# A change to a kernel

A Trainium2 kernel in raw Bass. Each change is traced through the code before it is run; then its result is given, and at the end why.

## The inputs

From the reference program:

~~~python
D_MODEL = 1024
BATCH = 1
SEQ = 512
DEPTH = 1
MIX_WIDTH = D_MODEL
MLSTM_WIDTH = D_MODEL // 2
MLSTM_HEADS = 4
MLSTM_HEAD_DIM = MLSTM_WIDTH // MLSTM_HEADS
CHUNK = 64
CONV_WIDTH = 4
POOL_WIDTH = MIX_WIDTH - MLSTM_WIDTH
POOL_WINDOWS = (2, 4, 8, 16)
POOL_GROUP = POOL_WIDTH // len(POOL_WINDOWS)
N_IN = 4 * MLSTM_WIDTH + 2 * MLSTM_HEADS + POOL_WIDTH
MEM_LEN = 256
XATTN_HEADS = 4
XATTN_HEAD_DIM = D_MODEL // XATTN_HEADS
N_EXPERTS = 16
N_GROUPS = 4
EXPERTS_PER_GROUP = N_EXPERTS // N_GROUPS
TOP_K = 2
D_EXPERT = D_MODEL // 4
MOE_BLOCK = 128
DEEPNORM_ALPHA = (2 * DEPTH) ** 0.25
DEEPNORM_BETA = (8 * DEPTH) ** -0.25
LN_EPS = 1e-5
GRID_W = 64
CTX_LEN = 256
N_MIXERS = 3
HY_ORDER = 2
HY_FILTER_WIDTH = 64
HY_EMB_DIM = 33
HY_INNER_MLPS = 2
HY_DECAY_TARGET = 1e-2
HY_SHORT_DECAY_PCT = 0.3
HY_LONG_DECAY_PCT = 1.5
RW_HEAD_DIM = 64
RW_HEADS = D_MODEL // RW_HEAD_DIM
RW_DECAY_LORA = max(32, int(round(1.8 * D_MODEL ** 0.5 / 32)) * 32)
RW_GN_EPS = 64e-5
def setup_inputs(seed=0):
    out = dict(first_inputs(seed))
    for name, value in second_inputs(seed + 1).items():
        if name != "x":
            out[name + "_2"] = value
    return out
def setup_inputs(seed=0):
    import zlib
    import numpy as np
    out = dict(_drawn_inputs(seed))
    spreads = {}
    factors = {'b_i': 64.0,
     'head_norm_g': 4.231,
     'router_bias': 2.877,
     'ln_moe_b': 2.857,
     'hy_b_in_2': 3.639,
     'hy_conv_b_2': 3.456,
     'hy_f_b1_2': 2.795,
     'hy_f_freq_2': 8.0,
     'hy_b_out_2': 3.732,
     'pool_scale': 3.311}
    for name, (base, spread) in spreads.items():
        noise = np.random.default_rng([zlib.crc32(name.encode()), seed]).standard_normal(out[name].shape)
        drawn = base * np.exp(spread * noise) if base else spread * noise
        out[name] = __import__('jax').numpy.asarray(drawn.astype(out[name].dtype))
    for name, factor in factors.items():
        out[name] = (out[name] * factor).astype(out[name].dtype)
    return out
~~~

## The kernel

This version passes the check below. Parts that the changes do not touch are left out, as marked.

~~~python
from contextlib import ExitStack
import numpy as np
import concourse.bass as bass
from concourse import mybir
P = 128
D = 1024
KD = D // P
S = 512
ST = S // P
MEM = 256
HEADS = 4
DH = 128
# ... lines 13 to 26 left out
UNIT = 2048
COLS = UNIT // KD
RING = 5
# ... lines 30 to 32 left out
WHOLE = 12
# ... lines 34 to 39 left out
ALU = mybir.AluOpType
ACT = mybir.ActivationFunctionType
AX = mybir.AxisListType.X
STREAM = [("mod", 24), ("in", 10), ("mix", 4), ("xkv", 8), ("xq", 4), ("xo", 4), ("hyin", 12), ("hyout", 4)]
BASE = {}
_n = 0
for _name, _units in STREAM:
    BASE[_name] = _n
    _n += _units
UNITS = _n
HIGH = 4
MOE1_UNITS = 6 * PAIRS - 3
HYOUT_SLOT = [5, 0, 1, 4]
BY_SLOTS = [(0, 1), (4, 3)]
BACK_SLOT = 2
TURN = {name: BASE[name] - BASE["in"] for name, _ in STREAM[1:]}
HYIN_END = TURN["hyin"] + 12
IN_ORDER = (0, 1, 2, 3, 4, 5, 8, 9, 6, 7)
MOD_EARLY = 16
MOD_SUMS = 4
SPECTRUM_AT = [(2 * f + 1, 2 * f + 2) for f in range(6)] + [(13, 13), (14, 15)]
def starting_at(p):
    return [f for f, at in enumerate(SPECTRUM_AT) if at[0] == p]
def ending_at(p):
    return [f for f, at in enumerate(SPECTRUM_AT) if at[1] == p]
HY_FIRST = 3
def split_slot(n):
# ... lines 67 to 72 stand in the diff
    return 1 if p == PAIRS - 1 else 2
ROWS_BACK = 156
PADS = 3
ROOT_ROWS = ROWS_BACK + 2 * ST + 3 * KD + KD
TURN_OF = [0, 1, 12, 2, 8, 3, 13, 4, 9, 5, 14, 6, 10, 7, 11, 15]
FIRST_SPILL = min(p for p in range(PAIRS) if TURN_OF[p] >= NE // 2)
def first_up(p):
    return 0 if p == 0 else 6 * p - 2
VECS = [("conv", 32), ("head_g", 4), ("pool_scale", 4), ("ln_mix_g", 8), ("ln_mix_b", 8), ("ln_x_g", 8),
        ("ln_x_b", 8), ("ln_moe_g", 8), ("ln_moe_b", 8), ("mod_b", 48), ("ln_g2", 16), ("ln_b2", 16),
        ("hy_b_in", 24), ("hy_conv_w", 72), ("hy_conv_b", 24), ("hy_f_bias", 16), ("hy_b_out", 8), ("c", 8)]
VAT = {}
_n = 0
for _name, _units in VECS:
    VAT[_name] = _n
    _n += _units
NVEC = _n
TWO_PI = 6.283185307179586
PI_HI = 6.28125
PI_LO = TWO_PI - PI_HI
ROUND = 12582912.0
PI_IN = 3.1415925
QUARTERS = 4
QC = D // QUARTERS
CHUNKS = 2 * QUARTERS
HALF = S // 2
def folded_tables():
# ... lines 100 to 148 left out
class Count:
# ... lines 150 to 154 left out
    def inc(self, ins, by=1):
        ins.then_inc(self.sem, by)
        self.n += by
# ... lines 158 to 168 left out
def build(nc, ins, out):
    with ExitStack() as ctx:
# ... lines 171 to 179 left out
        ring = under("ring", [P, WHOLE, UNIT])
        w_low = [part(f"weights_low{r}", [P, UNIT]) for r in range(RING + 1)]
        w_high = [part(f"weights_high{r}", [P, UNIT]) for r in range(HIGH)]
# ... lines 183 to 217 left out
        tiny = sb("tiny", [P, 4, 8])
# ... lines 219 to 232 left out
        mod_in.append(ring[:, RING, :].rearrange("p (k n) -> p k n", k=KD))
# ... lines 234 to 256 left out
        k_out = ring[:, RING1, :].rearrange("p (a j n) -> p a j n", a=2, j=4)
        fw3 = ring[:, RING1 + 1, :]
        window = [ring[:, RING1 + 2, 1024 * b:1024 * b + 1024].rearrange("p (k n) -> p k n", k=ST) for b in range(2)]
# ... lines 260 to 295 left out
        picked = [ring[:, 0:2, :].rearrange("p a (t n) -> p (a t) n", n=D), region(4, 0, ST, D)]
# ... lines 297 to 307 left out
        pos_late, pos_early = [ring[:, RING + 1 - h, :].rearrange("p (k n) -> p k n", n=S // 2) for h in range(2)]
# ... lines 309 to 313 left out
        back_table = ring[:, BACK_SLOT, :].rearrange("p (m k n) -> p m k n", m=4, k=2)
        folded = [ring[:, 9, 1024 * b:1024 * b + 1024].rearrange("p (m a n) -> p m a n", m=2, a=2) for b in range(2)]
        zf_first = w_high[(HYIN_END - 4) % HIGH]
# ... lines 317 to 323 left out
        by_kc = [ring[:, BY_SLOTS[b][0], :].rearrange("p (j a n) -> p j a n", j=4, a=2) for b in range(2)]
        by_ks = [ring[:, BY_SLOTS[b][1], :].rearrange("p (j a n) -> p j a n", j=4, a=2) for b in range(2)]
        k_in = [ring[:, 6 + b, :].rearrange("p (a j n) -> p a j n", a=2, j=4) for b in range(2)]
# ... lines 327 to 344 left out
        def two_units(r):
            return ring[:, r:r + 2, :].rearrange("p a n -> p (a n)")
# ... lines 347 to 364 left out
        ln_stat = scratch[:, :, 0:P]
# ... lines 366 to 369 left out
        s_used = sem("units_used")
# ... lines 371 to 413 left out
        s_rstd = sem("rstd")
# ... lines 415 to 419 left out
        s_lnc = sem("ln_centred")
# ... lines 421 to 471 left out
        def _(sp):
            used = Count(s_used)
            turn = [0]
            arrived = s_arrived
            def load(src, columns=WIDE, held=None):
                slots = len(arrived)
                slot_ = turn[0] % slots
                if used.i is not None or turn[0] >= slots:
                    sp.wait_ge(s_used, used.at(1 - slots))
                dst = moe2_slot[slot_][:, 0:columns] if arrived is s_arrived2 else ring[:, slot_, :]
                if held is None:
                    sp.dma_start(dst, src).then_inc(arrived[slot_], 16)
                else:
                    sp.dma_start(dst, src, cond=held).then_inc(arrived[slot_], 16)
                used.n += 1
                turn[0] += 1
                return slot_
# ... lines 489 to 498 left out
            sp.dma_start(ring[:, 0, 0:half], ins["stream"][BASE["in"]][:, 0:half]).then_inc(s_first, 16)
            sp.dma_start(x[:, 2:4, :], ins["x"][:, 2:4, :]).then_inc(s_x[1], 16)
            sp.dma_start(ring[:, 0, half:UNIT], ins["stream"][BASE["in"]][:, half:UNIT]).then_inc(arrived[0], 16)
# ... lines 502 to 539 left out
            sp.wait_ge(s_used, used.at())
# ... lines 541 to 580 left out
            assert phase_a == TURN["hyin"] and phase_a % RING == 0
            last_up, last_down = MOE1_UNITS - 11, MOE1_UNITS - 7
            assert [(last_up + 2 + n) % RING1 for n in range(2)] == [HY_FIRST, HY_FIRST + 1]
            sp.wait_ge(s_used, TURN["hyin"] + last_up + 4)
            for u in range(2):
                sp.dma_start(ring[:, HY_FIRST + u, :], ins["stream"][BASE["hyin"] + u])\
# ... lines 587 to 590 left out
            sp.wait_ge(s_used, TURN["hyin"] + last_down + 2)
            sp.dma_start(pos_early, ins["pos"][:, :, S // 2:S]).then_inc(s_pos, 16)
            sp.wait_ge(s_used, used.at(-2))
# ... lines 594 to 597 left out
            for u in range(2, 12):
                load(ins["stream"][BASE["hyin"] + u])
# ... lines 600 to 602 left out
            def spectrum_in(i):
                order, q = i // QUARTERS, i % QUARTERS
                sp.dma_start(ring[:, 6 + i % 2, :].rearrange("p (r n) -> p r n", r=8),
                             ins["spectra"][2 * (q // 2) + order, :, :, QC * (q % 2):QC * (q % 2) + QC])\
                    .then_inc(s_kin[i % 2], 16)
            def hyout_in(u):
                sp.dma_start(ring[:, HYOUT_SLOT[u], :], ins["stream"][BASE["hyout"] + u]).then_inc(s_hyo[u], 16)
                used.n += 1
            sp.wait_ge(s_used, uses_through(HYIN_END - 2))
            sp.wait_ge(s_kst, 16 * CHUNKS)
            spectrum_in(0)
            sp.dma_start(ring[:, BACK_SLOT, :], back_const).then_inc(s_tab, 16)
            sp.wait_ge(s_used, uses_through(HYIN_END - 1))
# ... lines 616 to 627 left out
            with sp.Fori(0, NE // 2) as i:
                used.enter(i, 24)
                for name in ("w1", "w3"):
                    for k in range(KD // 2):
                        for e in range(2):
                            if name == "w1" and 2 * k + e in freed_by:
                                sp.wait_ge(s_used, uses_through(freed_by[2 * k + e]))
# ... lines 635 to 651 left out
        def _(pool):
# ... lines 653 to 716 left out
            for p in range(PAIRS):
                if p + 2 < PAIRS:
                    pool.wait_ge(s_used, TURN["hyin"] + first_up(p) + 1)
# ... lines 720 to 737 left out
            for i in range(CHUNKS):
# ... lines 739 to 744 left out
                pool.tensor_tensor(kc[:, :, 0, :], kc[:, :, 0, :], ks[:, :, 1, :], ALU.subtract).then_inc(s_k, 1)
# ... lines 746 to 752 left out
        def _(pe):
            bk_a = Banks(psum, [0, 1, 2, 3], s_ma, s_ea)
            bk_d = Banks(psum, [4, 5, 6, 7], s_md, s_ed)
            unit_no = Count(s_used)
# ... lines 757 to 763 left out
            def mm(o, lhs, rhs, start, stop, ends=None, tr=False):
# ... lines 765 to 768 left out
                if ends is not None:
                    ends.filled.inc(ins_)
# ... lines 771 to 779 left out
            def unit():
                slots = len(arrived)
                slot_ = turn[0] % slots
                turns = turn[0] // slots + 1
                v = 16 * turns if unit_no.i is None else unit_no.i * (16 * unit_no.per // slots) + 16 * turns
                pe.wait_ge(arrived[slot_], v)
                turn[0] += 1
                unit_no.n += 1
                return moe2_slot[slot_] if arrived is s_arrived2 else ring[:, slot_, :]
            def used():
                owed.append(s_used)
            def enter(i, rounds, per_units, per_a, per_d):
                unit_no.enter(i, per_units)
                bk_a.filled.enter(i, per_a)
                bk_d.filled.enter(i, per_d)
                return turn[0], rounds
            def leave(entry):
                t0, rounds = entry
                for c_ in (unit_no, bk_a.filled, bk_d.filled):
                    c_.leave(rounds)
                turn[0] = t0 + unit_no.per * rounds
            low_parts = Count(s_wlo)
            tiles_split = [0]
            def split_unit(wait=True):
                n, slot_ = low_parts.n, split_slot(low_parts.n)
                if wait:
                    pe.wait_ge(s_wlo, low_parts.at(1))
# ... lines 807 to 813 stand in the diff
                mm(o, lhs[1], rhs[0], False, stop, ends if stop else None)
            def project(units, high, low, b, n=S, fresh=0, halves=False, busy=0, then=lambda u: None,
                        ahead=lambda u, j: None):
                for u in range(units):
                    if u == 0 and fresh:
                        w = split_unit(not halves)
                        o = [begin(b), begin_next(b)]
                        keep_busy(o[0], busy)
                        for k in range(KD):
                            if halves and k == 0:
                                pe.wait_ge(s_fwlo, 1)
                            if halves and k == KD // 2:
                                pe.wait_ge(s_wlo, low_parts.n)
                            if k < fresh:
                                tiles_split[0] += 1
                                pe.wait_ge(s_flo, tiles_split[0])
                            for j in range(2):
                                at = slice(COLS * k + P * j, COLS * k + P * j + P)
                                product(o[j][:, 0:n], [w_[:, at] for w_ in w], [high[:, k, :], low[:, k, :]],
                                        k == 0, k == KD - 1, b)
                        used()
                        then(u)
                        continue
                    w = split_unit()
                    for j in range(COLS // P):
                        ahead(u, j)
                        o = begin(b)
# ... lines 841 to 867 left out
            ln_no = [0]
# ... lines 869 to 881 left out
            def along_rows(stat, ready=lambda: None, first=0):
                o = begin(bk_d)
                keep_busy(o, first)
                ready()
                for t in range(ST):
                    pick = ident[:, 32 * t:32 * t + 1].broadcast_to([P, P])
                    mm(o[:, P * t:P * t + P], pick, stat, True, True, bk_d if t == ST - 1 else None)
            def layer_norm(src, sq, ready, means=token_means):
                means(src, ready)
                read(bk_d)
                along_rows(ln_stat[:, 0, :])
                token_means(sq, lambda k: pe.wait_ge(s_lnq, KD * ln_no[0] + k + 1), 4, 1)
                ln_no[0] += 1
                along_rows(ln_stat[:, 1, :], lambda: pe.wait_ge(s_rstd, HEADS + ln_no[0]), 6)
# ... lines 896 to 1029 left out
            def after_values(u):
                if u == 0:
                    pe.wait_ge(s_rstd, HEADS + ln_no[0])
                    along_rows(ln_stat[:, 1, :])
# ... lines 1034 to 1037 left out
            along_rows(ln_stat[:, 0, :])
            project(4, mem_high, mem_low, bk_a, MEM, fresh=2)
            token_means(region(5), lambda k: pe.wait_ge(s_lnq, k + 1))
            ln_no[0] += 1
# ... lines 1042 to 1268 left out
                    for j in range(4):
                        n = 4 * half + j
                        mm(o[:, P * j:P * j + P], x_tok[:, t, P * n:P * n + P], ident[:], True, True,
                           bk_a if j == 3 else None, tr=True)
            def tile_sums(*sums):
                for k in range(KD):
                    for o, src, t in sums:
                        mm(o[32 * t:32 * t + 32, 0:P], mean_w[:, 0:32], src[:, k, P * t:P * t + P], k == 0,
                           k == KD - 1, bk_d if k == KD - 1 and t == ST - 1 else None)
            def means_of(t):
                if t < 2:
                    pe.wait_ge(s_px, t + 1)
                else:
                    pe.wait_ge(s_rowe, 2 * (t - 1))
                return means_o, x, t
            def squares_of(t):
                pe.wait_ge(s_lnq, KD * ln_no[0] + 2 * t + 2)
                return squares_o, region(2), t
            for t in range(ST - 1):
                rows_turned(t, begin_next(bk_d))
            means_o, squares_o = begin(bk_d), begin_next(bk_d)
            pe.wait_ge(s_ed, bk_d.filled.at(3 - len(bk_d.banks)))
            rows_turned(ST - 1, bk_d.bank(2))
            tile_sums(means_of(0), means_of(1))
            tile_sums(squares_of(0), means_of(2))
            tile_sums(squares_of(1), means_of(ST - 1))
            tile_sums(squares_of(2), squares_of(ST - 1))
# ... lines 1296 to 1302 stand in the diff
            bk_f = bk_d
            def fold_turned(i):
                pe.wait_ge(s_fold, i + 1)
                for a in range(2):
                    o = begin(bk_t)
                    for k in range(2):
                        for m in range(2):
                            mm(o[:, QC * k + P * m:QC * k + P * m + P], folded[i % 2][:, m, a, P * k:P * k + P],
                               ident[:], True, True, bk_t if k == 1 and m == 1 else None, tr=True)
            def forward(i):
                pe.wait_ge(s_te, 2 * i + 2)
                for j in range(4):
                    o = begin(bk_f)
                    odd, r = j // 2, j % 2
                    for cs in range(2):
                        part = odd ^ cs
                        for k in range(2):
                            product(o[:, QC * cs:QC * cs + QC],
                                    [f[:, 2 * cs + odd, k, P * r:P * r + P] for f in fold_table],
                                    [z[:, part, k, :] for z in z_parts(i)],
                                    k == 0, k == 1, bk_f if cs == 1 else None)
            def inverse(i):
                pe.wait_ge(s_k, 2 * i + 2)
                c, s_ = by_kc[i % 2], by_ks[i % 2]
                for m in range(2):
                    o = begin(bk_i)
                    for pq in range(2):
# ... lines 1330 to 1360 left out
            along_rows(ln_stat[:, 0, :])
            keep_busy(begin(bk_a), 4)
            sums = [begin(bk_d), begin_next(bk_d)]
            for k in range(KD + 1):
                if k < KD:
                    pe.wait_ge(s_lnc, KD * ln_no[0] + k + 1)
# ... lines 1367 to 1369 left out
                if k:
                    pe.wait_ge(s_lnq, KD * ln_no[0] + k)
# ... lines 1372 to 1374 left out
            ln_no[0] += 1
# ... lines 1376 to 1383 left out
            pe.wait_ge(s_rstd, HEADS + ln_no[0])
            for t in range(ST):
                pick = ident[:, 32 * t:32 * t + 1].broadcast_to([P, P])
                mm(o[:, P * t:P * t + P], pick, ln_stat[:, 1, :], True, True, bk_a if t == ST - 1 else None)
# ... lines 1388 to 1490 left out
            for k in range(KD + 1):
                for n, (src, done) in enumerate(((x, k), (region(3), k - 1))):
# ... lines 1493 to 1496 left out
                    else:
                        pe.wait_ge(s_lnq, KD * ln_no[0] + done + 1)
                    for t in range(ST):
                        last = done == KD - 1 and t == ST - 1
                        mm(stats[n][32 * t:32 * t + 32, 0:P], mean_w[:, 0:32], src[:, done, P * t:P * t + P],
                           done == 0, done == KD - 1, bk_a if last else None)
            ln_no[0] += 1
            along_rows(ln_stat[:, 0, :], lambda: pe.wait_ge(s_row, 4))
            along_rows(ln_stat[:, 1, :], lambda: pe.wait_ge(s_rstd, HEADS + ln_no[0] + 2), 9)
        @block.scalar
        def _(act):
            bk = Banks(psum, [0, 1, 2, 3], s_ma, s_ea)
            step = Count(s_astep)
            inv_var = [0]
            ln_no = [0]
            def take():
                act.wait_ge(s_ma, bk.filled.at(1))
                o = bk.bank()
                bk.filled.n += 1
                return o
            def empty(o, dst, func=ACT.Identity, **more):
                bk.emptied.inc(act.activation(dst, o, func, **more))
            def let_go(o):
                bk.emptied.inc(act.activation(tiny[0:1, 0, 7:8], o[0:1, 0:1], ACT.Copy))
            high_parts = Count(s_whi)
            def split(units=1):
                for _ in range(units):
                    n = high_parts.n
                    if n < HYIN_END:
                        act.wait_ge(s_arrived[split_slot(n)], 16 * (n // RING + 1))
# ... lines 1527 to 1534 stand in the diff
                for k in range(KD):
                    act.wait_ge(s_lnc, KD * ln_no[0] + k + 1)
                    act.activation(sq[:, k, :], cen[:, k, :], ACT.Square).then_inc(s_lnq, 1)
                act.activation(tiny[0:1, 0, 6:7], zero[0:1, :], ACT.Sqrt)
                yield
                rstd(ln_stat[:, 1, :], ln_stat[:, 1, :])
                yield
                scale_out(cen, gain, shift, dst, parted, then)
            def scale_out(cen, gain, shift, dst, parted=False, then=lambda k: None):
                for k in range(KD):
                    act.wait_ge(s_lnm, KD * ln_no[0] + k + 1)
                    act.activation(dst[:, k, :], cen[:, k, :], ACT.Identity, bias=shift(k), scale=gain(k))\
                       .then_inc(s_lno, 1)
                    if parted:
                        high(f_high[:, k, :], cen[:, k, :], ACT.Identity, bias=shift(k), scale=gain(k))
                    then(k)
                ln_no[0] += 1
            def rstd(dst, src):
                inv_var[0] += 1
                act.wait_ge(s_rv, inv_var[0])
                act.activation(dst, src, ACT.Sqrt).then_inc(s_rstd, 1)
            def whole(steps):
                for _ in steps:
                    pass
            def modulation(first):
                empty(take()[:, 0:4], modc[:, 2 * first:2 * first + 4])
            def modulation_products(u):
                b = modulation_slot(u)
                act.wait_ge(s_min[b], 16 * modulation_use(u))
                for k in range(KD):
                    ins_ = act.activation(mod_in[b][:, k], mod_in[b][:, k], ACT.Copy, scale=csil[:, k:k + 1])
# ... lines 1566 to 1568 left out
            act.activation(tiny[0:1, 0, 6:7], zero[0:1, :], ACT.Copy)
# ... lines 1570 to 1574 left out
            act.activation(w_high[0][:, 0:half], ring[:, 0, 0:half], ACT.Copy).then_inc(s_fwhi, 1)
# ... lines 1576 to 1579 left out
            high_parts.inc(act.activation(w_high[0][:, half:UNIT], ring[:, 0, half:UNIT], ACT.Copy))
# ... lines 1581 to 1605 left out
            def values_out(u, t):
# ... lines 1607 to 1609 left out
                bk.emptied.inc(ins_)
# ... lines 1611 to 1615 left out
            step.inc(act.activation(rows[2], rows[2], ACT.Exp, scale=-1.0))
# ... lines 1617 to 1770 left out
                                  y_last[CAP * n:CAP * n + CAP, 0:512]).then_inc(s_yst[p % 2], 16)
            def spectrum_out(f, odd):
                if f and not odd:
                    act.wait_ge(s_kst, 16 * f)
                for j in range(2 * odd, 2 * odd + 2):
                    empty(take().rearrange("p (a n) -> p a n", a=2), k_out[:, :, j, :])
                if odd and f + 1 < CHUNKS:
                    act.wait_ge(s_ea, bk.emptied.at())
                    q, order = f // 2, f % 2
                    act.dma_start(ins["spectra"][2 * (q // 2) + order, :, :, QC * (q % 2):QC * (q % 2) + QC],
                                  k_out.rearrange("p a j n -> p (a j) n")).then_inc(s_kst, 16)
            silu_of(0)
            for p in range(1, PAIRS - 1):
                if p == 1:
                    hidden_out(0)
                silu_of(p)
                for f in starting_at(p):
                    act.wait_ge(s_folds, 2 * f + 2)
                    act.activation(tap_parts[0], tap_fold, ACT.Copy).then_inc(s_tfh, 1)
                block_out(p - 1)
                hidden_out(p)
                for f, (first, second) in enumerate(SPECTRUM_AT):
                    for odd, at in enumerate((first, second)):
                        if at == p and p < PAIRS - 2:
                            spectrum_out(f, odd)
            silu_of(PAIRS - 1)
            act.wait_ge(s_used, TURN["hyin"] + MOE1_UNITS - 3)
# ... lines 1798 to 1803 stand in the diff
                o = take()
                if n == PADS - 1:
                    bk.emptied.inc(act.activation(tiny[0:1, 0, 7:8], o[0:1, 0:1], ACT.Copy), PADS)
            act.activation(tiny[0:1, 0, 6:7], zero[0:1, :], ACT.Sqrt)
            act.wait_ge(s_pos, 16)
            for k in range(KD):
                ins_ = act.activation(pos_early[:, k, :], pos_early[:, k, :], ACT.Identity, bias=vcol("ln_moe_b", k))
            ins_.then_inc(s_posb, 1)
            def normal_rows(t):
                over, shift = row_stat(t, 14), row_stat(t, 15)
                act.wait_ge(s_rowv, t + 1)
                step.inc(act.activation(over, over, ACT.Sqrt))
                act.wait_ge(s_astep, step.at())
                step.inc(act.activation(shift, shift, ACT.Copy, scale=over))
                act.wait_ge(s_astep, step.at())
                act.activation(x_tok[:, t, :], x_tok[:, t, :], ACT.Identity, bias=shift, scale=over).then_inc(s_rown, 1)
            def rows_out(t, half):
                o = take()
                for n in range(4):
                    k = 4 * half + n
                    ins_ = act.activation(x[:, k, P * t:P * t + P], o[:, P * n:P * n + P], ACT.Identity,
                                          bias=vcol("ln_moe_b", k), scale=vcol("ln_moe_g", k))
                return ins_
            def squares_of(t):
                for half in range(2):
                    if t >= 2:
                        act.wait_ge(s_rowe, 2 * (t - 2) + half + 1)
                    elif half == 0:
                        act.wait_ge(s_px, t + 1)
                    tiles = slice(4 * half, 4 * half + 4)
                    act.activation(region(2)[:, tiles, P * t:P * t + P], x[:, tiles, P * t:P * t + P], ACT.Square)\
                        .then_inc(s_lnq, 1)
            normal_rows(0)
            for t in range(2):
                normal_rows(t + 1)
                for half in range(2):
                    bk.emptied.inc(rows_out(t, half))
            normal_rows(ST - 1)
            bk.filled.n += 4
            f = CHUNKS - 1
            act.dma_start(ins["spectra"][2 * (f // 4) + f % 2, :, :, QC * (f // 2 % 2):QC * (f // 2 % 2) + QC],
                          k_out.rearrange("p a j n -> p (a j) n")).then_inc(s_kst, 16)
            squares_of(0)
            squares_of(1)
            squares_of(2)
            squares_of(ST - 1)
            bk.emptied.inc(act.activation(tiny[0:1, 0, 7:8], zero[0:1, :], ACT.Copy), 4)
# ... lines 1851 to 1857 stand in the diff
                    act.activation(z_parts(i)[0][:, a], psum[:, a, :].rearrange("p (k n) -> p k n", k=2), ACT.Copy)\
                        .then_inc(s_bhi, 1)
            for n in range(3 * KD):
                if n == 3 * KD - 1:
                    high_of_fold(0)
                o = take()
                if n >= 2:
                    act.wait_ge(s_uc, n - 1)
                empty(o, hy_row[:, n % 2, :], bias=vcol("hy_b_in", n))
                if n % 2 == 1 and n < 2 * 9:
                    split()
            for i in range(CHUNKS + 1):
                if i + 1 < CHUNKS:
                    high_of_fold(i + 1)
                if i:
                    order, q = (i - 1) // QUARTERS, (i - 1) % QUARTERS
                    act.wait_ge(s_fold, i)
                    for m in range(2 * q, 2 * q + 2):
                        z = u_hy[0][:, m, :]
                        act.activation(z, z, ACT.Copy, scale=z_gain[:, 8 * order + m:8 * order + m + 1]).then_inc(s_zb, 1)
                    if i == CHUNKS - 2:
                        split()
                    if i == CHUNKS:
                        act.wait_ge(s_tf, 2 * CHUNKS)
                        split()
                    if order:
                        act.wait_ge(s_z1, i)
# ... lines 1885 to 1891 left out
            for k in range(KD):
                act.wait_ge(s_lnc, KD * ln_no[0] + k + 1)
                act.activation(region(5)[:, k, :], region(2)[:, k, :], ACT.Square).then_inc(s_lnq, 1)
            act.activation(tiny[0:1, 0, 6:7], zero[0:1, :], ACT.Sqrt)
            rstd(ln_stat[:, 1, :], ln_stat[:, 1, :])
# ... lines 1897 to 1902 left out
            for k in range(KD):
                act.wait_ge(s_lnm, KD * ln_no[0] + k + 1)
                act.activation(x[:, k, :], region(2)[:, k, :], ACT.Identity, bias=vcol("ln_b2", k),
                               scale=vcol("ln_g2", k)).then_inc(s_lno, 1)
            ln_no[0] += 1
# ... lines 1908 to 1928 left out
            rstd(ln_stat[:, 1, :], ln_stat[:, 1, :])
            for k in range(KD):
                act.wait_ge(s_lnm, KD * ln_no[0] + k + 1)
# ... lines 1932 to 1934 left out
        def _(dve):
# ... lines 1936 to 1938 left out
            ln_no = [0]
# ... lines 1940 to 1944 left out
            def done(ins_):
                bk.emptied.inc(ins_)
            def let_go(o):
                done(dve.tensor_copy(tiny[0:1, 1, 7:8], o[0:1, 0:1]))
            def after_bank():
                dve.wait_ge(s_ed, bk.emptied.at())
            def do(ins_):
                step.inc(ins_)
            def after():
                dve.wait_ge(s_step, step.at())
            def tt(dst, a, b, op):
                return dve.tensor_tensor(dst, a, b, op)
            def ts(dst, a, s1, op0, s2=None, op1=None):
                if op1 is None:
                    return dve.tensor_scalar(dst, a, s1, None, op0)
                return dve.tensor_scalar(dst, a, s1, s2, op0, op1)
            def stt(dst, a, scal, b, op0, op1):
                return dve.scalar_tensor_tensor(out=dst, in0=a, scalar=scal, in1=b, op0=op0, op1=op1)
            def inverse_var(o, dst, scale, eps):
                done(ts(dst, o, scale, ALU.mult, eps, ALU.add))
                after_bank()
                dve.reciprocal(dst, dst).then_inc(s_rv, 1)
                inv_var[0] += 1
                dve.wait_ge(s_rstd, inv_var[0])
            low_parts = Count(s_wlo)
            tiles_split = [0]
            banks_split = Count(s_bhi)
            def split(units=1):
                for _ in range(units):
# ... lines 1974 to 1980 stand in the diff
                banks_split.n += 1
                o = b.bank()
                b.filled.n += 1
                b.emptied.inc(tt(dst, o[:, 0:n], high.bitcast(F32), ALU.subtract))
            def low(dst, src, high):
                tiles_split[0] += 1
                dve.wait_ge(s_fhi, tiles_split[0])
                tt(dst, src, high.bitcast(F32), ALU.subtract).then_inc(s_flo, 1)
            def layer_norm(src, cen, eps=LN_EPS, between=lambda: None, inside=lambda: None, low_out=None):
                done(dve.tensor_copy(ln_stat[:, 0, :], take()[:, 0:P]))
                o = take()
                for k in range(KD):
                    tt(cen[:, k, :], src[:, k, :], o, ALU.subtract).then_inc(s_lnc, 1)
                let_go(o)
                between()
                inv_var[0] += 1
                done(ts(ln_stat[:, 1, :], take()[:, 0:P], eps, ALU.add))
                after_bank()
                dve.reciprocal(ln_stat[:, 1, :], ln_stat[:, 1, :]).then_inc(s_rv, 1)
                inside()
                o = take()
                for k in range(KD + 2):
                    if k < KD:
                        tt(cen[:, k, :], cen[:, k, :], o, ALU.mult).then_inc(s_lnm, 1)
                    if k == KD - 1:
                        let_go(o)
                    if k >= 2 and low_out is not None:
                        low_out(k - 2)
                ln_no[0] += 1
# ... lines 2010 to 2014 left out
            tt(w_low[0][:, 0:half], ring[:, 0, 0:half], w_high[0][:, 0:half].bitcast(F32), ALU.subtract)\
# ... lines 2016 to 2018 left out
            dve.wait_ge(s_whi, low_parts.at(1))
            low_parts.inc(tt(w_low[0][:, half:UNIT], ring[:, 0, half:UNIT], w_high[0][:, half:UNIT].bitcast(F32),
                             ALU.subtract))
# ... lines 2022 to 2025 left out
            def gates_first():
# ... lines 2027 to 2029 left out
                after_bank()
                stt(rows[2], rows[1], -1.0, rows[1], ALU.mult, ALU.max).then_inc(s_gb, 1)
            def gates_rest():
                dve.wait_ge(s_gl, 1)
                do(stt(rows[1], rows[1], 0.0, rows[2], ALU.min, ALU.subtract))
# ... lines 2035 to 2037 left out
                tt(rows[0], rows[0], rows[3], ALU.subtract).then_inc(s_row, 1)
# ... lines 2039 to 2056 left out
            def network(n):
# ... lines 2058 to 2061 left out
                after_bank()
                do(ts(r, a, 1.0 / TWO_PI, ALU.mult, ROUND, ALU.add))
                after()
                do(ts(r, r, ROUND, ALU.subtract))
# ... lines 2066 to 2092 left out
            for g in range(4):
# ... lines 2094 to 2102 left out
                do(stt(pooled[:, g, :], cur[:, 16:528], 1.0 / POOLW[g], u_pad[:, 16:528], ALU.mult, ALU.subtract))
                do(tt(route[:, 0, 0:16], cur[:, 16:32], pool16[:, g, :], ALU.mult))
                after()
                tt(pooled[:, g, 0:16], route[:, 0, 0:16], u_pad[:, 16:32], ALU.subtract).then_inc(s_pool, 1)
# ... lines 2107 to 2136 left out
            def scale(h):
# ... lines 2138 to 2147 left out
                dve.wait_ge(s_rstd, inv_var[0])
# ... lines 2149 to 2184 left out
            after_bank()
# ... lines 2186 to 2198 left out
            def shifted(h):
                if h >= 2:
                    dve.wait_ge(s_pread, h - 1)
                for t in range(ST):
# ... lines 2203 to 2205 left out
                    done(ts(p_exps[h % 2][:, t, :], o[:, 0:MEM], soft(h, t, 0), ALU.subtract))
# ... lines 2207 to 2223 left out
            after_bank()
# ... lines 2225 to 2319 left out
            do(tt(high_at, ends_at, spilled, ALU.subtract))
# ... lines 2321 to 2323 left out
            do(tt(shift, first64[:], high_at, ALU.subtract))
# ... lines 2325 to 2330 left out
            after_bank()
# ... lines 2332 to 2343 left out
            do(ts(upper, upper, ROUND, ALU.subtract))
# ... lines 2345 to 2362 left out
            after_bank()
# ... lines 2364 to 2377 left out
            def filter_low(f):
                dve.wait_ge(s_tfh, f + 1)
                tt(tap_parts[1], tap_fold, tap_parts[0].bitcast(F32), ALU.subtract).then_inc(s_tfl, 1)
# ... lines 2381 to 2386 left out
            def filter_taps(f):
# ... lines 2388 to 2394 left out
                after_bank()
                dve.memset(tiny[0:1, 0, 5:6], 0.0).then_inc(s_tapw, 1)
            def filter_folds(f):
                fwd, bwd = both_taps[:, :, 0, :], both_taps[:, :, 1, :]
                tt(even_odd[:, 0], fwd, bwd, ALU.add).then_inc(s_eo, 1)
                tt(even_odd[:, 1], fwd, bwd, ALU.subtract).then_inc(s_eo, 1)
                dve.wait_ge(s_eo, 2 * f + 2)
                tt(tap_fold[:, 1], even_odd[:, :, 0:2, :], even_odd[:, :, 2:4, :], ALU.subtract).then_inc(s_folds, 1)
# ... lines 2403 to 2412 left out
            def router_parts():
# ... lines 2414 to 2416 left out
                after_bank()
                do(ts(bias, bias, route[:, 5, 1:2], ALU.subtract))
# ... lines 2419 to 2431 left out
            def router_summed():
                done(dve.tensor_copy(route[:, 5, 8:57], take()[:, 0:49]))
                after_bank()
# ... lines 2435 to 2457 left out
            for p in range(PAIRS):
# ... lines 2459 to 2461 left out
                if p < PAIRS - 1:
                    up_part, at = o[:, FE:2 * FE], slice(0, P)
                else:
                    up_part, at = o[CAP:P, 0:FE], slice(CAP, P)
                tt(hid[at, p % 2, :], up_part, silu1[at, p % 2, :], ALU.mult).then_inc(s_hid, 1)
                dve.wait_ge(s_hid, p + 1)
                let_go(o)
                if p == PAIRS - 1:
                    split()
                for f in starting_at(p):
                    filter_low(f)
                if 0 < p < PAIRS - 1:
                    block_turned(p + 1)
                for f in starting_at(p):
                    filter_size(f)
                if p == 1:
                    dve.wait_ge(s_xrow, 16 * ST)
                    do(ts(x_tok, x_tok, ALPHA, ALU.mult))
                for f in ending_at(p):
                    filter_sums(f)
                    if f + 1 < CHUNKS:
                        filter_taps(f + 1)
                        filter_folds(f + 1)
                if p == 3:
                    bias_sum()
                if p == 4:
                    router_parts()
# ... lines 2489 to 2494 stand in the diff
            after()
            do(tt(z_gain[:], z_gain[:], filt_rn[:], ALU.add))
            after()
            do(dve.reciprocal(filt_rn[:], z_gain[:]))
            after()
            do(ts(minus_rn[:], filt_rn[:], -1.0, ALU.mult))
            do(tt(z_gain[:], tap0[:], filt_rn[:], ALU.mult))
            after()
            f_at = VAT["hy_f_bias"]
            do(tt(z_gain[:], z_gain[:], vec[:, f_at:f_at + 16], ALU.add))
            after()
            router_tables()
            for t in range(ST):
                dve.wait_ge(s_back[t][0], 16)
                do(stt(x_tok[:, t, :], picked[0][:, t, :], gate_of[:, 0, t:t + 1], x_tok[:, t, :], ALU.mult, ALU.add))
                after()
                dve.wait_ge(s_back[t][1], 16)
                stt(x_tok[:, t, :], picked[1][:, t, :], gate_of[:, 1, t:t + 1], x_tok[:, t, :], ALU.mult, ALU.add)\
                    .then_inc(s_cmb, 1)
                dve.wait_ge(s_cmb, t + 1)
                for half in range(2):
                    do(dve.bn_stats(row_stat(t, 6 * half, 6), x_tok[:, t, 512 * half:512 * half + 512]))
                after()
                do(dve.bn_aggr(row_stat(t, 12, 2), row_stat(t, 0, 12)))
                after()
                do(ts(row_stat(t, 15), row_stat(t, 12), -1.0, ALU.mult))
                do(ts(row_stat(t, 14), row_stat(t, 13), LN_EPS, ALU.add))
# ... lines 2522 to 2524 left out
                dve.wait_ge(s_ma, ROWS_BACK + 2 * t + half + 1)
                o = psum[:, (2 * t + half) % 4, :]
                for n in range(4):
                    k = 4 * half + n
                    ins_ = stt(x[:, k, P * t:P * t + P], o[:, P * n:P * n + P], vcol("ln_moe_g", k),
                               pos_early[:, k, P * (t - 2):P * (t - 2) + P], ALU.mult, ALU.add)
                ins_.then_inc(s_rowe, 1)
            assert ROWS_BACK % 4 == 0
            dve.wait_ge(s_posb, 1)
            for t in range(2, ST):
                for half in range(2):
                    rows_out(t, half)
            def low_h2(k):
                dve.wait_ge(s_lno, 2 * KD + k + 1)
                low(h2_low[:, k, :], h2[:, k, :], f_high[:, k, :])
            means, over, square = ln_stat[:, 0, :], ln_stat[:, 1, :], scratch[:, 0, P:2 * P]
            done(dve.tensor_copy(means, take()[:, 0:P]))
            after_bank()
            do(tt(square, means, means, ALU.mult))
            o = take()
            after()
            done(stt(over, o[:, 0:P], MOD_EPS, square, ALU.add, ALU.subtract))
            after_bank()
            dve.reciprocal(over, over).then_inc(s_rv, 1)
            inv_var[0] += 1
            dve.wait_ge(s_px, 2)
# ... lines 2551 to 2557 stand in the diff
                if k >= 2:
                    low_h2(k - 2)
                if k < KD:
                    if k == 0:
# ... lines 2562 to 2576 stand in the diff
                if i >= 2:
                    dve.wait_ge(s_tf, 2 * (i - 1))
                do(tt(folded[i % 2][:, :, 0, :], early, late, ALU.add))
                tt(folded[i % 2][:, :, 1, :], early, late, ALU.subtract).then_inc(s_fold, 1)
            def low_of_fold(i):
                high_, low_ = z_parts(i)
                for a in range(2):
                    dve.wait_ge(s_bhi, 2 * i + a + 1)
                    dve.tensor_tensor(low_[:, a], psum[:, a, :].rearrange("p (k n) -> p k n", k=2),
                                      high_[:, a].bitcast(F32), ALU.subtract).then_inc(s_te, 1)
            def conv_row(n):
                dst = u_hy[n // KD][:, n % KD, :]
                dve.wait_ge(s_ea, note["u_hy"] + n + 1)
                row = hy_row[:, n % 2, :]
                do(ts(dst, row, vcol("hy_conv_w", 24 + n), ALU.mult, vcol("hy_conv_b", n), ALU.add))
                after()
                do(stt(dst[:, 1:S], row[:, 0:S - 1], vcol("hy_conv_w", n), dst[:, 1:S], ALU.mult, ALU.add))
                after()
                stt(dst[:, 0:S - 1], row[:, 1:S], vcol("hy_conv_w", 48 + n), dst[:, 0:S - 1], ALU.mult, ALU.add)\
                    .then_inc(s_uc, 1)
            for n in range(3 * KD - 1):
                conv_row(n)
                if n % 2 == 1 and n < 2 * 9:
                    split()
                if n == 3 * KD - 3:
                    dve.wait_ge(s_uc, KD)
                    dve.wait_ge(s_used, uses_through(HYIN_END - 3))
# ... lines 2604 to 2607 left out
            def times_spectrum(i):
# ... lines 2609 to 2616 left out
                after_bank()
# ... lines 2618 to 2674 left out
            done(dve.tensor_copy(ln_stat[:, 0, :], take()[:, 0:P]))
            o = take()
            for k in range(KD):
                tt(region(2)[:, k, :], region(2)[:, k, :], o, ALU.subtract).then_inc(s_lnc, 1)
            let_go(o)
            ln_no[0] += 1
            done(dve.tensor_copy(token_sums[0], take()[:, 0:P]))
            o = take()
            do(ts(ln_stat[:, 1, :], o[:, 0:P], LN_EPS, ALU.add))
            done(dve.tensor_copy(token_sums[1], o[:, 0:P]))
            after()
            dve.reciprocal(ln_stat[:, 1, :], ln_stat[:, 1, :]).then_inc(s_rv, 1)
# ... lines 2687 to 2691 left out
            after_bank()
# ... lines 2693 to 2702 left out
            do(tt(spare, of_q[:, :, 1], spare, ALU.subtract))
            dve.wait_ge(s_rstd, inv_var[0])
# ... lines 2705 to 2721 left out
            do(tt(l3, l3, work, ALU.subtract))
            dve.wait_ge(s_rstd, inv_var[0])
# ... lines 2724 to 2731 left out
            tt(l3, l3, per_expert(largest), ALU.subtract).then_inc(s_r0, 1)
# ... lines 2733 to 2740 left out
            after_bank()
# ... lines 2742 to 2753 left out
            after_bank()
# ... lines 2755 to 2791 left out
            after_bank()
            n = note["stats"]
            first, second = [psum[:, (n + i) % 4, 0:P] for i in range(2)]
            means, over, square = ln_stat[:, 0, :], ln_stat[:, 1, :], scratch[:, 0, P:2 * P]
# ... lines 2796 to 2801 left out
            do(stt(over, second, LN_EPS, square, ALU.add, ALU.subtract))
# ... lines 2803 to 2805 left out
            for k in range(KD):
                tt(region(2)[:, k, :], x[:, k, :], o, ALU.subtract).then_inc(s_lnc, 1)
            dve.wait_ge(s_lnc, KD * ln_no[0] + KD)
# ... lines 2809 to 2851 left out
def _layout(a):
# ... lines 2853 to 2865 left out
    parts = {
        "mod": slabs(a["mod_w_2"][0]), "in": slabs(np.concatenate([w_in[:, :m], w_in[:, m + 8:]], 1)),
        "mix": slabs(a["w_mix_out"][0]), "xkv": slabs(a["w_xkv"][0]), "xq": slabs(a["w_xq"][0]),
        "xo": slabs(a["w_xo"][0]), "hyin": slabs(a["hy_w_in_2"][0]),
# ... lines 2870 to 2895 left out
def kernel(**inputs):
# ... lines 2897 to 2903 left out
    ins = {name[3:]: nc.dram_tensor(name, v.shape, F32, kind="ExternalInput").ap() for name, v in arrays.items()}
    ins["spectra"] = nc.dram_tensor("in_spectra", (4, P, 8, 512), F32, kind="Internal").ap()
# ... lines 2906 to 2910 left out
~~~

## The check

Each version is built for the chip and then run in the instruction-level simulator with its race detector on. The run must end, and the outputs must be finite and agree with the reference within bounds. A version can fail by a data race, a semaphore race, a deadlock, NaN or inf, wrong values, a read of memory that it has not written, or a refusal by the build. The simulator fills memory that was never written with NaN and refuses most reads of bytes that still belong to an earlier tile.

## Change 1, to the kernel above

~~~diff
--- before.py
+++ after.py
@@ -67,6 +67,10 @@
     if n < TURN["hyin"]:
         return n % RING
     return (n + HY_FIRST) % RING if n < HYIN_END else HYOUT_SLOT[n - HYIN_END]
+def high_slot(n):
+    return {TURN["hyin"] + 1: 1, TURN["hyin"] + 3: 3}.get(n, n % HIGH)
+def high_before(n):
+    return TURN["hyin"] + 3 if n == TURN["hyin"] + 5 else n - HIGH
 def uses_through(u):
     return u + 1 + (MOE1_UNITS if u >= TURN["hyin"] else 0)
 def experts_of(p):
@@ -807,7 +811,7 @@
                 low_parts.n += 1
                 turn[0] += 1
                 unit_no.n += 1
-                return w_high[n % HIGH][:], w_low[slot_][:]
+                return w_high[high_slot(n)][:], w_low[slot_][:]
             def product(o, lhs, rhs, start, stop, ends):
                 mm(o, lhs[0], rhs[0], start, False)
                 mm(o, lhs[0], rhs[1], False, False)
@@ -1296,7 +1300,7 @@
             ln_no[0] += 1
             pe.wait_ge(s_ed, bk_d.filled.at(-1))
             along_rows(ln_stat[:, 0, :])
-            along_rows(ln_stat[:, 1, :], lambda: pe.wait_ge(s_rstd, HEADS + ln_no[0]), 6)
+            along_rows(ln_stat[:, 1, :], lambda: pe.wait_ge(s_rstd, HEADS + ln_no[0]), 2)
             note["u_hy"] = bk_a.filled.n
             bk_t = Banks(psum, [0, 1], s_tf, s_te)
             bk_i = Banks(psum, [2, 3], s_if, s_ie)
@@ -1527,8 +1531,8 @@
                     else:
                         act.wait_ge(s_hyo[n - HYIN_END], 16)
                     if n >= HIGH:
-                        act.wait_ge(s_used, uses_through(n - HIGH))
-                    high_parts.inc(act.activation(w_high[n % HIGH][:], ring[:, split_slot(n), :], ACT.Copy))
+                        act.wait_ge(s_used, uses_through(high_before(n)))
+                    high_parts.inc(act.activation(w_high[high_slot(n)][:], ring[:, split_slot(n), :], ACT.Copy))
             def high(dst, src, func=ACT.Copy, **more):
                 act.activation(dst, src, func, **more).then_inc(s_fhi, 1)
             def layer_norm(cen, sq, gain, shift, dst, parted=False, then=lambda k: None):
@@ -1798,6 +1802,7 @@
             split()
             block_out(PAIRS - 2, lambda: hidden_out(PAIRS - 1))
             last_block_out(PAIRS - 1)
+            split()
             for odd in range(2):
                 spectrum_out(CHUNKS - 1, odd)
             for n in range(PADS):
@@ -1851,7 +1856,7 @@
             rstd(ln_stat[:, 1, :], ln_stat[:, 1, :])
             scale_out(region(1), lambda k: modp[:, 8 + k:9 + k], lambda k: modc[:, k:k + 1], h2, True)
             act.wait_ge(s_kst, 16 * CHUNKS)
-            split(2)
+            split()
             def high_of_fold(i):
                 for a in range(2):
                     act.wait_ge(s_tf, 2 * i + a + 1)
@@ -1974,7 +1979,7 @@
                     n = low_parts.n
                     slot_ = split_slot(n)
                     dve.wait_ge(s_whi, low_parts.at(1))
-                    low_parts.inc(tt(w_low[slot_][:], ring[:, slot_, :], w_high[n % HIGH][:].bitcast(F32),
+                    low_parts.inc(tt(w_low[slot_][:], ring[:, slot_, :], w_high[high_slot(n)][:].bitcast(F32),
                                      ALU.subtract))
             def low_of_bank(b, dst, high, n=S):
                 dve.wait_ge(s_bhi, banks_split.at(1))
@@ -2489,6 +2494,7 @@
                 if p == 6:
                     router_summed()
                     columns_paired()
+            split()
             after()
             after_bank()
             do(stt(z_gain[:], tap0[:], -1.0, tap0[:], ALU.mult, ALU.max))
@@ -2551,7 +2557,7 @@
             dve.wait_ge(s_rowe, 4)
             centre = take()
             cen = region(1)
-            for k in range(KD // 2):
+            for k in range(2):
                 tt(cen[:, k, :], x[:, k, :], centre, ALU.subtract).then_inc(s_lnc, 1)
             spread = None
             for k in range(KD + 2):
@@ -2562,15 +2568,15 @@
                         spread = take()
                     dve.wait_ge(s_lnc, KD * ln_no[0] + k + 1)
                     tt(cen[:, k, :], cen[:, k, :], spread, ALU.mult).then_inc(s_lnm, 1)
-                if k + KD // 2 < KD:
-                    n = k + KD // 2
-                    tt(cen[:, n, :], x[:, n, :], centre, ALU.subtract).then_inc(s_lnc, 1)
-                if k == KD // 2 - 1:
+                if k + 2 < KD:
+                    tt(cen[:, k + 2, :], x[:, k + 2, :], centre, ALU.subtract).then_inc(s_lnc, 1)
+                if k == KD - 3:
                     let_go(centre)
                 if k == KD - 1:
+                    after_bank()
                     let_go(spread)
             ln_no[0] += 1
-            split(2)
+            split()
             def fold(i):
                 z = u_hy[0][:, 2 * (i % QUARTERS):2 * (i % QUARTERS) + 2, :]
                 early, late = z[:, :, 0:HALF], z[:, :, :HALF - 1:-1]
~~~

### Trace

1. Hunks in order.
 - `high_slot(n)` and `high_before(n)` are new: a map from unit to `w_high` buffer, and the unit whose use must precede an overwrite.
 - PE `split_unit` returns `w_high[high_slot(n)]`.
 - PE passes 2 instead of 6 to `along_rows` for the spread (a `bk_d` bank).
 - ACT `split` waits `uses_through(high_before(n))` and writes `w_high[high_slot(n)]`.
 - ACT gains a `split()` after `last_block_out`; the later `split(2)` becomes `split()`.
 - DVE `split` reads `w_high[high_slot(n)]`.
 - DVE gains a `split()` after the pair loop; the later `split(2)` becomes `split()`.
 - The DVE layer norm runs two subtractions ahead instead of four, moves `let_go(centre)` to k = 5, and adds `after_bank()` before `let_go(spread)`.

2. Constants. Units after "mod": 10+4+8+4+4 = 30, so `TURN["hyin"]` = 30 and `HYIN_END` = 42. `TURN_OF` has 16 entries indexed by pair, so PAIRS = 16 and `MOE1_UNITS` = 93. The builder's assert, (82+2) % RING1 = 3, fits RING1 = 9.

3. Buffer map. `high_slot`: 30→2, 31→1, 32→0, 33→3, 34→2, 35→3, 36→0, 37→1, 38→2. Does every overwrite wait for the previous holder?
 - Unit 31 takes buffer 1, last held by 29; `high_before` gives 27, hence s_used ≥ 28, which alone does not cover 29. ACT, however, has already executed `act.wait_ge(s_used, TURN["hyin"] + MOE1_UNITS - 3)` = 120, which lies past unit 29's use (30).
 - Unit 33 takes buffer 3, held by 27; the wait is on 29.
 - Unit 34 takes buffer 2 after 30, and 36 takes 0 after 32: both use n−4.
 - Unit 35 takes buffer 3, held by 33; `high_before(35)` = 33.
 - Unit 37 takes buffer 1, held by 31; the wait is on 33, which is later.
 From 38 on the map is n % 4 with the holder at n−4. Writer, PE reader and DVE reader all call the same function, so the names agree.

4. Can the stronger wait of unit 35 deadlock? ACT issues 33 after n = 1, 34 after n = 3 and 35 after n = 5. Unit 35 waits s_used ≥ 34 + 93 = 127, the use of unit 33, which covers output tiles 6 and 7. PE needs the banks of tiles 2 and 3, emptied at n = 2 and 3, and low part 33, which DVE splits after `conv_row(1)`. `used()` only appends to `owed`; if the increment rides on the next matmul (that body is left out), that matmul belongs to tile 8, unit 34. It needs tile 4's bank, emptied at n = 4, and low part 34, split after `conv_row(3)`. All of this precedes ACT's wait, so no cycle closes.

5. Split counts. Before: ACT 1 + 2 + 9 (odd n below 18) = 12. After: 1 + 1 + 1 + 9 = 12. DVE likewise: one at p = 15, one after the loop, one after the norm, then nine. Units 30 to 41 keep their order on both engines, so `low_parts.at(1)` and PE's waits keep their meaning.

6. Source of the early split. Unit 31 is in slot (31+3) % 5 = 4; the wait is `s_arrived[4]` ≥ 16·7. SP loads slots 3 and 4 after s_used ≥ 30+82+4 = 116, meaning MoE units 0 to 85 are done. Later MoE units 86 to 92 use slots 5, 6, 7, 8, 0, 1, 2. `pos_early` is slot 5 and `picked[0]` slots 0 and 1, so neither hits slot 4. The load needs nothing that ACT does after the new split. No block there.

7. Does the earlier split remove an ordering that `split(2)` gave? `folded` lies in ring slot 9, as does `k_out`. DVE's `fold` must follow the last spectrum store. ACT still runs `act.wait_ge(s_kst, 16 * CHUNKS)` before splitting unit 32, and DVE's remaining `split()` waits s_whi ≥ 33 before `fold`. That chain remains. Unit 32 lies in slot 0, under `picked[0]`, and is not moved earlier.

8. The early destinations are `w_high[1]` and `w_low[4]`. Prior PE use of `w_low[4]` is unit 29, and DVE inherits ACT's s_used ≥ 120 through s_whi. Might MoE data occupy either until the combine? The one printed alias is `zf_first` = `w_high[2]`, untouched here. The allocations of the MoE buffers and of `region` are left out, so a hidden overlay cannot be settled. The 31/33 swap steers away from `w_high[3]`, and the split stands after `last_block_out`. No printed access collides.

9. DVE norm by hand. Before the loop, subtractions 0 and 1. At k = 0: `spread = take()`, wait s_lnc for 1, multiply 0, subtract 2. At k = 3: `low_h2(1)`, wait for 4 (tile 3 was subtracted at k = 1), multiply 3, subtract 5. At k = 5: multiply 5, subtract 7, and then `k == KD - 3` releases `centre`. At k = 6 and 7 no subtraction remains; `low_h2` finishes at k = 9. Each tile is subtracted once before its wait, and `centre` is released after its last reader. s_lnc still totals KD.

10. Both `let_go` calls write `tiny[0:1, 1, 7:8]`. Formerly the first came at k = 3 and `low_h2(5)` at k = 7 waited, through ACT, for multiply 5, which stands after it. Now the first follows multiply 5, so that chain no longer covers it. The Trainium skill's VectorE page says consecutive DVE instructions do not make memory visible by order alone. The new `after_bank()` waits s_ed at the count including `let_go(centre)`, which closes the write-after-write. Its increment precedes it on the same queue, so it does not hang.

11. `low_h2(k-2)` needs ACT's s_lno for tile k−2, which needs s_lnm from multiply k−2, issued two trips earlier. ACT's `scale_out` waits only on s_lnm, so releasing `centre` later cannot block it. The spread row has its own bank, filled after s_rstd, which precedes these subtractions; no circular wait appears.

12. The `along_rows` change only alters the argument of `keep_busy`, whose body is left out. The real matmuls into the same bank start after the s_rstd wait with start True, so 2 instead of 6 fillers leave the values unchanged.

13. Weighing: slots, counts, waits and the reordered norm all close. The riskiest new access is unit 31's early write to `w_high[1]` and `w_low[4]`; prior weight use is closed by the s_used ≥ 120 wait, while an unseen overlay remains the residual risk, which would show as a race. The forecast is a pass.

Verdict before the run: it passes the check (chance of passing: 75 in 100).

### Result

The version passed the check. It also gave the right result on a Trainium2 chip.

## Why change 1 passed

A near version failed with a data race:

~~~text
RaceCondition: Single-core race (core 0)
WRITE(tiny) without proper synchronization with prior op WRITE(tiny) which is DVE instruction #689, but this WRITE is only synchronized with DVE instructions through #688.
Prior Instruction I-11064 : DVE TensorCopy out=[dt.float32@tiny_set+15:[[32, 1], [1, 1]]] in=[dt.float32@psum_set+3584:[[4096, 1], [1, 1]]]  update:S[dve_emptied]++1
Current Instruction I-11075 : DVE TensorCopy out=[dt.float32@tiny_set+15:[[32, 1], [1, 1]]] in=[dt.float32@psum_set+2048:[[4096, 1], [1, 1]]]  update:S[dve_emptied]++1
~~~

From that version to this one:

~~~diff
--- before.py
+++ after.py
@@ -2574,4 +2574,5 @@
                     let_go(centre)
                 if k == KD - 1:
+                    after_bank()
                     let_go(spread)
             ln_no[0] += 1
~~~

The easiest place to break is the reuse of the dump element in `let_go`: both calls write `tiny[0:1, 1, 7:8]`. With the two-ahead subtraction, `let_go(centre)` runs at k = 5, after multiply 5 and subtract 7.

At k = 7, `low_h2(5)` reaches back only to multiply 5, through ACT's `s_lno`. The `s_lnc` wait for tile 7 reaches subtract 7, the instruction just before `let_go(centre)`. So the `let_go(spread)` write was one instruction short of ordered.

The message shows this: prior write #689 reads psum at 3584 (bank 7, centre), the current one at 2048 (bank 4, spread), ordered only "through #688". #688 is likely subtract 7. The added `after_bank()` waits on `s_ed`, which counts `let_go(centre)`.

In the earlier kernel the call sat at k = 3, so multiply 5, waited on by `low_h2(5)`, came after it and covered it. The message decides the rule: on DVE, a rewrite of the same element needs a wait or an explicit drain reaching the earlier write. The VectorE page of the Trainium skill measures only read-after-write. Whether the near version harms a chip: not run.

The unit moves also hold: ACT's `TURN["hyin"] + MOE1_UNITS - 3` wait, 120, covers unit 29's use at 30.

The trace in hindsight. The forecast was right. Step 10 decided it: it named the write-after-write on `tiny` and the `after_bank()` that closes it. It left out the `s_lnc` wait at k = 7, which reaches subtract 7, still one short.
Step 11 is false in "filled after s_rstd, which precedes these subtractions": what precedes them on DVE is the reciprocal that raises `s_rv`. No printed wait puts `s_rstd` before subtractions 0 and 1. Its conclusion stands, since ACT's root needs only `s_rv`.
Recounted and right: the buffer map, 120, 127, 116, twelve splits, slot 4.
Steps 8 and 12 rested on left-out lines (the MoE overlays, `keep_busy`). The pass settles both for the simulator, and the chip gave the right result.

To carry over. When a loop is rescheduled so that a release moves later, check every shared dump element the releases write: among the waits before the second write, find the one that reaches furthest and see whether it reaches the first write itself, or only the instruction before it.
